# A change to a kernel

A Trainium2 kernel in raw Bass. Each change is traced through the code before it is run; then its result is given, and at the end why.

## The inputs

From the reference program:

~~~python
D_MODEL = 1024
BATCH = 1
SEQ = 512
DEPTH = 2
DEC_BATCH = 8
DEC_SEQ = 4
PAST_LEN = 2048
PAGE_SIZE = 128
N_MIXERS = 2
N_NSA = (DEPTH + 1) // 2
N_GDN = DEPTH // 2
MEM_LEN = 256
HEAD_DIM = 64
NSA_HEADS = 12
NSA_KV_HEADS = 2
NSA_GROUP = NSA_HEADS // NSA_KV_HEADS
NSA_WIDTH = NSA_HEADS * HEAD_DIM
NSA_KV_COLS = NSA_KV_HEADS * HEAD_DIM
CMP_STRIDE = 16
CMP_BLOCK = 2 * CMP_STRIDE
CMP_HIDDEN = 128
SLC_BLOCK = 64
SLC_TOPN = 16
WINDOW = 512
SLC_QBLOCK = 64
WIN_QBLOCK = 128
GDN_HEADS = 6
GDN_DK = 128
GDN_DV = 128
GDN_WIDTH = GDN_HEADS * GDN_DV
GDN_CONV = 4
GDN_CONV_CH = 2 * GDN_HEADS * GDN_DK + GDN_HEADS * GDN_DV
GDN_CHUNK = 64
XA_HEADS = 4
XA_DIM = 64
XA_WIDTH = XA_HEADS * XA_DIM
MIX_WIDTH = NSA_WIDTH + XA_WIDTH
NSA_MIX_IN = NSA_WIDTH + 6 * NSA_KV_COLS + 3 * NSA_HEADS
NSA_IN = NSA_MIX_IN + XA_WIDTH
GDN_MIX_IN = GDN_CONV_CH + GDN_WIDTH + 2 * GDN_HEADS
GDN_IN = GDN_MIX_IN + XA_WIDTH
D_FF = 4 * D_MODEL
NORM_EPS = 1e-6
L2_EPS = 1e-6
NEG_INF = -1e30
~~~

The reference program's inputs, by name, type and shape:

~~~text
x_prompt: float32 [1, 512, 1024]
x_sample: float32 [8, 4, 1024]
mem_prompt: float32 [1, 256, 1024]
cache_nsa_kv: float32 [160, 128, 1, 4, 2, 64]
cache_nsa_win: float32 [8, 1, 512, 2, 2, 64]
state_gdn_s: float32 [8, 1, 6, 128, 128]
state_gdn_conv: float32 [8, 1, 3, 2304]
cache_mem_kv: float32 [8, 2, 256, 2, 4, 64]
page_table: int32 [8, 16]
norm_mix_g: float32 [2, 1024]
norm_mem_g: float32 [2, 1024]
w_mem_kv: float32 [2, 1024, 512]
nsa_w_in: float32 [1, 1024, 1828]
cmp_pe_k: float32 [1, 32, 64]
cmp_w1_k: float32 [1, 32, 64, 128]
cmp_w2_k: float32 [1, 128, 64]
cmp_pe_v: float32 [1, 32, 64]
cmp_w1_v: float32 [1, 32, 64, 128]
cmp_w2_v: float32 [1, 128, 64]
gdn_w_in: float32 [1, 1024, 3340]
gdn_conv_w: float32 [1, 4, 2304]
gdn_a_log: float32 [1, 6]
gdn_dt_bias: float32 [1, 6]
gdn_norm_g: float32 [1, 128]
w_out: float32 [2, 1024, 1024]
norm_ffn_g: float32 [2, 1024]
w_up: float32 [2, 1024, 4096]
w_down: float32 [2, 4096, 1024]
final_norm_g: float32 [1024]
~~~

## The kernel

This version passes the check below. Parts that the changes do not touch are left out, as marked.

~~~python
from contextlib import ExitStack
import numpy as np
import concourse.bass as bass
from concourse import mybir
F32 = mybir.dt.float32
I32 = mybir.dt.int32
ALU = mybir.AluOpType
ACT = mybir.ActivationFunctionType
AX = mybir.AxisListType
P = 128
D = 1024
KT = D // P
TP, NS, DT = 512, 8, 4
TS = NS * DT
TT_ = TP + TS
# ... lines 16 to 22 left out
NCP = TP // 16 - 1
# ... lines 24 to 27 left out
GH = 6
# ... lines 29 to 31 left out
NSA_T, GDN_T = 15, 27
# ... lines 33 to 35 left out
XQ1, BA, GQ, GK, GV, GZ = 0, 2, 3, 9, 15, 21
# ... lines 37 to 43 left out
COMMON = Table(("ident", P), ("ones", P), ("g_mix", 2, KT), ("g_mem", 2, KT), ("g_ffn", 2, KT), ("g_fin", KT),
               ("pe", 2, 16), ("w2", 2, HD), ("conv_w", 18, 4), ("g_o", 1), ("a_log", GH), ("dt_bias", GH),
               ("eps", 1), ("one", 1))
PROMPT_T = Table(("dist", TP), ("cdist", 4, NCP), ("cvis", 4), ("nslope", 12))
# ... lines 48 to 79 left out
def build(nc, x_in, mem_in, w_in, common_in, prompt_in, sample_in, gdn_in, pages_in, win_in, mcache_in, conv_in,
          state_in, table_in, y_out, kv_out, win_out, conv_out_p, conv_out_s, state_out_p, state_out_s, mem_out):
    with ExitStack() as ctx:
        sem = lambda name: ctx.enter_context(nc.semaphore(name))
        TOTAL = 53060
        sbuf = ctx.enter_context(nc.sbuf_tensor("sbuf", [P, TOTAL], F32))
        pages_sb = ctx.enter_context(nc.sbuf_tensor("page_table", [1, NS * NPAGE], I32))
        psum = ctx.enter_context(nc.psum_tensor("psum", [P, 8, 512], F32))
        bank = lambda b: psum[:, b, :]
# ... lines 89 to 92 left out
        _, C = top.table(COMMON)
# ... lines 94 to 105 left out
        mixT = hT
# ... lines 107 to 134 left out
        CX = NKV * TP // 16 + 2
# ... lines 136 to 140 left out
        s_sb = [a.take(4, TP) for _ in range(2)] + [None]
        vn = view(ring[3][:, 1024:2048], 2, 4, P)
        a = free()
        qs = [ring[3][:, 0:TP], ring[3][:, TP:2 * TP], a.take(TP)]
        prompt_ap, PT = a.table(PROMPT_T)
        s_sb[2] = a.take(4, TP)
# ... lines 147 to 185 left out
        gproj = a.take(GDN_T, TT_)
# ... lines 187 to 207 left out
        cacc = gdn_b.take(2, TP)
# ... lines 209 to 222 left out
        sg = [view(t.rearrange("p s v -> p (s v)"), 2, 4, P) for t in sg] + \
             [gproj[:, GK + 2 * i:GK + 2 * i + 2, 0:TP].rearrange("p c (s v) -> p c s v", s=4) for i in range(3)]
# ... lines 225 to 265 left out
        cn_sq, cn_ss, cn_std, cn_rec, cn_bc, cn_ready = map(sem, ("cn_sq", "cn_ss", "cn_std", "cn_rec", "cn_bc",
                                                                  "cn_ready"))
# ... lines 268 to 306 left out
        ident, ones = C["ident"], C["ones"]
        block = ctx.enter_context(nc.Block())
        @block.sync
        def _(sp):
# ... lines 311 to 330 left out
            def sequence(s):
                at = [sp.value_load(pages_sb[0:1, s * NPAGE + p:s * NPAGE + p + 1], min_val=0, max_val=NPHYS - 1)
                      for p in range(NPAGE)]
                def pages(to, cols, landed):
                    for p in range(NPAGE):
                        sp.dma_start(to[s % 2][:, p, :],
                                     pages_in[bass.ds(at[p], 1), :, cols].rearrange("a p n -> (a p) n"))\
# ... lines 338 to 422 left out
        ident, ones = C["ident"], C["ones"]
# ... lines 424 to 459 left out
        def compressed_first(pe):
            pe.wait_ge(hid_ready, 1)
            for kv in range(NKV):
                pe.matmul(bank(7)[64 * kv:64 * kv + 64, 0:NCB], C["w2"][:, 0, :], chid[:, 0, kv, 0:NCB],
                          start=True, stop=True)
            for kv in range(NKV):
                last = pe.matmul(bank(7)[0:NCB, P + 64 * kv:P + 64 * kv + 64], chid[:, 1, kv, 0:NCB], C["w2"][:, 1, :],
                                 start=True, stop=True)
            last.then_inc(kvc_done, 1)
        def chunks_of_prompt(dve):
            dve.wait_ge(act_out, CV + 1)
            for kind in range(2):
                for kv in range(NKV):
                    src_ = proj[64 * kv:64 * kv + 64, CK + kind, 0:TP].rearrange("p (c l two) -> p two l c", two=2, l=8)
                    for two in range(2):
                        dve.tensor_copy(xtp[64 * two:64 * two + 64, kind, :, 32 * kv:32 * kv + 32], src_[:, two, :, :])
                last = dve.tensor_copy(xtp[:, kind, :, 64:66],
                                       C["pe"][:, kind, :].rearrange("p (half l) -> p l half", half=2))
# ... lines 478 to 485 left out
        def pe_nsa_prompt(pe):
# ... lines 487 to 491 left out
            pe.transpose(bank(0)[0:TS, 192:228], proj[0:36, GT, TP:TT_], ident[0:36, 0:36])
# ... lines 493 to 497 left out
            for kv in range(NKV):
                mm(bank(6)[64 * kv:64 * kv + 64, 0:NCP], C["w2"][:, 0, :], phid[:, 0, kv, 0:NCP], start=True, stop=True)
            for kv in range(NKV):
                last = mm(bank(7)[0:NCP, 64 * kv:64 * kv + 64], phid[:, 1, kv, 0:NCP], C["w2"][:, 1, :],
# ... lines 502 to 557 left out
        def act_nsa_prompt(act, own):
# ... lines 559 to 576 left out
            def queries(g):
                if g >= 3:
                    act.wait_ge(ps_done, 2 * scored(g - 3))
                f(qs[g % 3], proj[:, Q0 + g, 0:TP], ACT.Copy, scale=HD ** -0.5).then_inc(qs_ready, 1)
# ... lines 581 to 611 left out
        def dve_nsa_prompt(dve, own):
            tt, ts, stt = dve.tensor_tensor, dve.tensor_scalar, dve.scalar_tensor_tensor
# ... lines 614 to 616 left out
            def biased(n):
# ... lines 618 to 623 left out
                for r in range(4):
                    if r == 2:
                        dve.wait_ge(ps_done, 2 * n + 2)
                    stt(out=s[:, r, 0:nk], in0=PT["dist"][:, TP - nk:TP], scalar=slope(r % 2), in1=bank(r)[:, 0:nk],
                        op0=ALU.mult, op1=ALU.add)
                for kv in range(NKV):
                    last = stt(out=sc[:, kv, 0:NCP], in0=PT["cdist"][:, qt, :], scalar=slope(kv),
# ... lines 631 to 646 left out
            def output(n):
                dve.wait_ge(po_done, n + 1)
                g, qt = unit(n)
                dve.tensor_copy(mixT[:, g, P * qt:P * (qt + 1)], bank(7)[:, 0:P]).then_inc(prompt_done, 1)
# ... lines 651 to 659 left out
        def pe_nsa_sample(pe):
# ... lines 661 to 675 left out
            def compressed(s):
                pe.wait_ge(hid_ready, s + 1)
                for kv in range(NKV):
                    mm(bank(6)[64 * kv:64 * kv + 64, 0:NCB], C["w2"][:, 0, :], chid[:, 0, kv, 0:NCB],
                       start=True, stop=True)
                for kv in range(NKV):
                    last = mm(bank(6)[0:NCB, P + 64 * kv:P + 64 * kv + 64], chid[:, 1, kv, 0:NCB], C["w2"][:, 1, :],
# ... lines 683 to 691 left out
            def scores(s):
# ... lines 693 to 696 left out
                pg, kn = page_kv[s % 2], slice(TP + DT * s, TP + DT * (s + 1))
# ... lines 698 to 816 left out
        def dve_nsa_sample(dve, own):
            tt, ts = dve.tensor_tensor, dve.tensor_scalar
            own(dve.memset(qb, 0.0))
            def queries(s):
                if s:
                    dve.wait_ge(sc_done, s)
                kn = slice(TP + DT * s, TP + DT * (s + 1))
# ... lines 824 to 833 left out
            for s in range(NS):
# ... lines 835 to 893 left out
                for kv in range(NKV):
                    r = slice(64 * kv, 64 * kv + 64)
                    last = dve.tensor_copy(mixT[r, 0:NG, TP + DT * s:TP + DT * (s + 1)],
                                           bank(0)[r, 32 * kv:32 * kv + 24].rearrange("p (g t) -> p g t", g=NG))
                last.then_inc(seq_done, 1)
        CHUNKS = [(P, slice(P * i, P * (i + 1)), 3, 3) for i in range(4)] + [(TS, slice(TP, TT_), 1, 0)]
# ... lines 900 to 904 left out
        def lengths(pe, c):
            if c == 0:
                pe.wait_ge(gexp_pre, 1)
            pe.wait_ge(cn_sq, c + 1)
            for ci, (R, cols, _, _) in enumerate(CHUNKS):
                at = 5 * GH * (c // GH) + GH * ci + c % GH
                last = pe.matmul(bank(7)[0:R, at:at + 1], sq[:, c % 2, cols], ones[:, 0:1], start=True, stop=True)
            last.then_inc(cn_ss, 1)
        def gate_inputs(pe):
            pe.wait_ge(act_out, evac_base["gdn_in"] + BA + 1)
            for j in range(4):
                pe.transpose(bank(7)[:, 304 + 16 * j:316 + 16 * j], gproj[0:12, BA, P * j:P * (j + 1)], ident[0:12, 0:12])
            pe.transpose(bank(7)[0:TS, 368:380], gproj[0:12, BA, TP:TT_], ident[0:12, 0:12]).then_inc(ba_done, 1)
# ... lines 918 to 925 left out
        def gates_act(act, own):
            f = act.activation
            act.wait_ge(gate_pre, 1)
            own(f(nea, C["a_log"], ACT.Exp))
            own(f(spl, spl, ACT.Exp, scale=-1.0))
            f(spl, spl, ACT.Ln, bias=C["one"])
# ... lines 932 to 940 left out
        def gates_dve(dve, own):
# ... lines 942 to 945 left out
            dve.tensor_tensor(a_, a_, C["dt_bias"].unsqueeze(1).to_broadcast([P, 5, GH]), ALU.add).then_inc(ban_read, 1)
# ... lines 947 to 975 left out
        def output_sums(pe, ci, to):
            pe.wait_ge(cn_sq, 2 * GH + ci + 1)
            R = CHUNKS[ci][0]
# ... lines 979 to 981 left out
        def spread_prompt(pe, c):
            pe.wait_ge(cn_rec, 1)
            if c >= 2:
                pe.wait_ge(cn_ready, c - 1)
            for ci, (R, cols, _, _) in enumerate(CHUNKS[0:4]):
                last = pe.matmul(bank(c % 2)[:, cols], rinv[:, ci, c:c + 1].to_broadcast([P, P]), ident,
# ... lines 988 to 996 left out
        def pe_gdn(pe):
# ... lines 998 to 1008 left out
            def running_sums(ci):
                R = CHUNKS[ci][0]
# ... lines 1011 to 1016 left out
            for ci, (R, cols, squares, merges) in enumerate(CHUNKS):
                kT = lambda h: gproj[:, GK + h, cols]
                qT = lambda h: gproj[:, GQ + h, cols]
# ... lines 1020 to 1030 left out
                for x, (h0, h1) in enumerate(HALVES):
                    for h in range(h0, h1):
                        y = slice(P * (h - h0), P * (h - h0 + 1))
                        pe.transpose(bank(BC[x])[0:R, y], kT(h), ident)
                        last = pe.transpose(bank(BD[x])[0:R, y], gproj[:, GV + h, cols], ident)
# ... lines 1036 to 1135 left out
            pe.wait_ge(cn_ready, GH + 1)
        def column_squares(act, first, tiles, src_):
            for c in tiles:
                if c >= 2:
                    act.wait_ge(cn_ss, first + c - 1)
                act.activation(sq[:, c % 2, :], src_(c), ACT.Square).then_inc(cn_sq, 1)
        def act_gdn(act, own):
            f = act.activation
            n = [Inverse(), Inverse()]
            def decays(ci):
                R = CHUNKS[ci][0]
# ... lines 1147 to 1151 left out
            def output_squares(ci):
                R, cols = CHUNKS[ci][0:2]
                act.wait_ge(oc_ready, min(2 * ci + 2, 9))
                act.wait_ge(kq_done, 2 * ci + 2)
                f(view(osq[:, 0:GH * R], GH, R), mixT[:, 0:GH, cols], ACT.Square).then_inc(cn_sq, 1)
            decays(0)
            act.wait_ge(bexp_ready, 1)
            for ci, (R, cols, squares, merges) in enumerate(CHUNKS):
# ... lines 1160 to 1192 left out
                if R == P:
# ... lines 1194 to 1196 left out
                    for x in range(2):
                        act.wait_ge(oc_done, 2 * ci + x + 1)
                        out(x, mixT[:, :, cols], BB, P).then_inc(oc_ready, 1)
# ... lines 1200 to 1213 left out
                f(mixT[:, 0:GH, cols], view(bank(5)[:, 0:GH * TS], GH, TS), ACT.Copy).then_inc(oc_ready, 1)
# ... lines 1215 to 1219 left out
        def conv_tile(dve, own, c):
            w, x, acc = C["conv_w"], gproj[:, GQ + c, 0:TP], cacc[:, c % 2, :]
# ... lines 1222 to 1224 left out
            dve.tensor_copy(cout_p[:, c, :], gproj[:, GQ + c, TP - 3:TP])
            own(dve.tensor_scalar(acc, x, w[:, c, 3:4], None, ALU.mult))
            for i in range(1, 4):
                last = dve.scalar_tensor_tensor(out=acc[:, i:TP], in0=x[:, 0:TP - i], scalar=w[:, c, 3 - i:4 - i],
                                                in1=acc[:, i:TP], op0=ALU.mult, op1=ALU.add)
# ... lines 1230 to 1232 left out
        def conv_samples(dve, own, part):
# ... lines 1234 to 1238 left out
            new = gproj[:, GQ + c0:GQ + c1, TP:TT_].rearrange("p c (s t) -> p c s t", s=NS)
# ... lines 1240 to 1242 left out
            wi = lambda i, n: bcast(C["conv_w"][:, c0:c1, i], P, c1 - c0, NS, n)
# ... lines 1244 to 1251 left out
        def dve_gdn(dve, own):
            tt, ts, stt = dve.tensor_tensor, dve.tensor_scalar, dve.scalar_tensor_tensor
# ... lines 1254 to 1257 left out
            def decay_rows(ci):
                R, U = CHUNKS[ci][0], GC["cum" if ci < 4 else "cum_s"]
# ... lines 1260 to 1264 left out
            def exponents(ci):
                R, MASK = CHUNKS[ci][0], GC["mask" if ci < 4 else "mask_s"]
                dve.wait_ge(gc_done, ci + 1)
                for x, (h0, h1) in enumerate(HALVES):
                    for h in range(h0, h1):
                        last = stt(out=dec[0:R, h, 0:R], in0=bank(BD[x])[0:R, R * (h - h0):R * (h - h0 + 1)],
                                   scalar=gcn[0:R, ci, h:h + 1], in1=MASK[0:R, 0:R], op0=ALU.subtract,
                                   op1=ALU.subtract)
                last.then_inc(gc_ready, 1)
            exponents(0)
            for ci, (R, cols, squares, merges) in enumerate(CHUNKS):
                heads = lambda t, k=3: t[0:R, 0:R].unsqueeze(1).to_broadcast([R, k, R])
                half = lambda t, x: t[0:R, HALVES[x][0]:HALVES[x][1], 0:R]
                from_bank = lambda pair, x, width=R: view(bank(pair[x])[0:R, 0:3 * width], 3, width)
                dve.wait_ge(dexp_ready, ci + 1)
                dve.wait_ge(kq_done, 2 * ci + 2)
                for x, (h0, h1) in enumerate(HALVES):
                    for h in range(h0, h1):
                        stt(out=bm[0:R, h, 0:R], in0=bank(BA_[x])[0:R, R * (h - h0):R * (h - h0 + 1)],
                            scalar=br2[0:R, ci, h:h + 1], in1=dec[0:R, h, 0:R], op0=ALU.mult, op1=ALU.mult)
                    if x and ci:
                        last = stt(out=rinv[:, ci - 1, :], in0=bank(BB[1])[:, 3 * P:3 * P + GH], scalar=1.0 / P,
                                   in1=qn[:, ci - 1, :], op0=ALU.mult, op1=ALU.add)
                        if ci == 4:
                            last.then_inc(cn_var, 1)
                    tt(half(qd, x), from_bank(BB, x), half(dec, x), ALU.mult).then_inc(bm_ready, 1)
                for x in range(2):
                    dve.wait_ge(bm_ready, 2 * ci + x + 1)
                    tt(half(pw, x), half(bm, x), heads(GC["diag"]), ALU.mult)
                for x in range(2):
                    dve.wait_ge(tr_done, 2 * ci + x + 1)
                    own(tt(half(pwt, x), from_bank(BA_, x), heads(GC["diag_t"]), ALU.mult))
                    tt(half(tt_, x), half(pwt, x), heads(ident), ALU.add).then_inc(inv_dve[x], 1)
                    n[x].dve += 1
                    dve.tensor_copy(half(qt_, x), from_bank(BB, x)).then_inc(qt_ready, 1)
                def beta_values(x):
                    dve.wait_ge(kv_done, 2 * ci + x + 1)
                    h0, h1 = HALVES[x]
                    for h in range(h0, h1):
                        last = ts(vb[0:R, h, :], bank(BD[x])[0:R, P * (h - h0):P * (h - h0 + 1)], br[0:R, ci, h:h + 1],
                                  None, ALU.mult)
                    last.then_inc(vb_ready, 1)
                def decayed_queries():
                    return tt(qg[:, :, 0:R], gproj[:, GQ:GQ + GH, cols], egr[:, :, 0:R], ALU.mult)
                def add(t, pair, x):
                    return tt(half(t, x), half(t, x), from_bank(pair, x), ALU.add)
                for k in range(squares):
                    if k < squares - 1:
                        for x in range(2):
                            n[x].pe += 2
                            dve.wait_ge(inv_pe[x], n[x].pe)
                            dve.tensor_copy(half(pwt, x), from_bank(BB, x))
                    for x in range(2):
                        n[x].pe += 1 if k < squares - 1 else 2
                        dve.wait_ge(inv_pe[x], n[x].pe)
                        dve.wait_ge(inv_dve[x], n[x].dve)
                        if k == squares - 1 and merges:
                            tt(half(pw, x), half(bm, x), heads(GC["off"][:, 0, :], 3), ALU.mult)
                        add(tt_, BC, x).then_inc(inv_dve[x], 1)
                        n[x].dve += 1
                    if k < squares - 1:
                        beta_values(k)
                if not merges:
                    beta_values(0)
                    beta_values(1)
                    own(decayed_queries())
                else:
                    decayed_queries()
                for k in range(merges):
                    if k == 1:
                        decay_rows(ci + 1)
                    for x in range(2):
                        n[x].pe += 2 if k else 3
                        dve.wait_ge(inv_pe[x], n[x].pe)
                        dve.wait_ge(inv_dve[x], n[x].dve)
                        if k < merges - 1:
                            tt(half(pw, x), half(bm, x), heads(GC["off"][:, k + 1, :], 3), ALU.mult)
                        add(tt_, BC, x).then_inc(inv_dve[x], 1)
                        n[x].dve += 1
                        if k < merges - 1:
                            add(tn, BB, x).then_inc(inv_dve[x], 1)
                            n[x].dve += 1
                if R == P:
                    exponents(ci + 1)
                    for x, (h0, h1) in enumerate(HALVES):
                        dve.wait_ge(sup_mm, 2 * ci + x + 1)
                        for h in range(h0, h1):
# ... lines 1352 to 1360 stand in the diff
                dve.tensor_copy(qt_[TS:2 * TS, :, 0:TS], ident[TS:2 * TS, TS:2 * TS].unsqueeze(1)
                                .to_broadcast([TS, GH, TS]))
                dve.wait_ge(nwt_ready, 2 * ci + 2)
                def state_rows(h):
                    if h >= 2:
                        dve.wait_ge(vns_done, h - 1)
                    frames = wq[:, h % 2, :].rearrange("p (s c) -> p s c", s=NS)
                    for at, t in ((0, nwt), (TS, qg)):
                        last = dve.tensor_copy(frames[:, :, at:at + DT], t[:, h, 0:TS].rearrange("p (s t) -> p s t", s=NS))
                    last.then_inc(wq_ready, 1)
                state_rows(0)
                state_rows(1)
                for h in range(GH):
                    dve.wait_ge(vns_ready, h + 1)
                    tt(vx, vo[0:TS, h % 2, :].unsqueeze(1).to_broadcast([R, NS, P]), bcast(GC["seq"][0:R, :], R, NS, P),
                       ALU.mult).then_inc(vx_ready, 1)
                    if h + 2 < GH:
                        state_rows(h + 2)
# ... lines 1379 to 1386 stand in the diff
            dve.wait_ge(cn_ss, 2 * GH + 1)
            stt(out=rinv[0:TS, 4, :], in0=bank(2)[0:TS, 0:GH], scalar=1.0 / P, in1=qn[0:TS, 4, :], op0=ALU.mult,
                op1=ALU.add).then_inc(cn_var, 1)
            dve.wait_ge(cn_std, 2)
            dve.reciprocal(rinv[0:TS, 4, :], rinv[0:TS, 4, :]).then_inc(cn_rec, 1)
            dve.wait_ge(cn_bc, GH + 1)
            tt(x, x, view(bank(2)[:, TS:TS * (GH + 1)], GH, TS), ALU.mult).then_inc(cn_ready, 1)
        @block.tensor
        def _(pe):
            mm = pe.matmul
            def square_sums(n, k, at=None):
                at = k if at is None else at
                pe.wait_ge(sq_ready, at + n * KT + 1)
                for half in range(2):
                    last = mm(both(3)[:, half, :], ones, halves_of(sq[:, k % 2, :])[:, half, :],
                              start=k == 0, stop=k == KT - 1)
                last.then_inc(sq_used, 1)
            def gemm(name, ktiles, rhs, inputs=None, norm=None, after=None):
                wb, tiles, eb = wbase[name], TILES[name], evac_base[name]
                evac = act_out if name in ("nsa_in", "up0", "gdn_in", "up1") else dve_out
                per = 8 if ktiles == KT else 2
                def tile(i, j, t):
                    if not isinstance(t, int) or t >= 2:
                        pe.wait_ge(evac, eb + t - 1)
                    elif name[:4] == "down":
                        pe.wait_ge(act_out, evac_base[f"up{name[4]}"] + 31 + t)
                    for k in range(ktiles):
                        hp = j // 2 if ktiles == KT else 2 * j + k // 16
                        slot = (wb + hp) % 4
                        if (ktiles == KT and j % 2 == 0 and k == 0) or (ktiles != KT and k % 16 == 0):
                            pe.wait_ge(in_panel[slot], 16 * (panel_uses(slot, wb + hp) + i))
                        if ktiles == KT:
                            lhs = view(ring[slot], KT, 256)[:, k, P * (j % 2):P * (j % 2 + 1)]
                        else:
                            lhs = view(ring[slot], 16, P)[:, k % 16, :]
                        if inputs and j == 0:
                            pe.wait_ge(inputs[0], inputs[1] + k + 1)
                        for half in range(2):
                            last = mm(both(j % 2)[:, half, :], lhs, halves_of(rhs(k))[:, half, :],
                                      start=k == 0, stop=k == ktiles - 1)
                    last.then_inc(pe_out, 1)
                first = 1 if norm else 0
                trips = tiles // per if tiles >= 2 * per and not after else 0
                for t in range(per * first if trips else 0):
                    tile(0, t, t)
                    if t:
                        square_sums(norm, t - 1)
                if trips:
                    with pe.Fori(first, trips) as i:
                        for j in range(per):
                            tile(i, j, i * per + j)
                            if norm:
                                square_sums(norm, (j - 1) % 2 + 2, i * per + j - 1)
                for t in range(trips * per, tiles):
                    tile(t // per, t % per, t)
                    if after:
                        after(t)
                    if norm and t:
                        square_sums(norm, t - 1)
                if norm:
                    square_sums(norm, KT - 1)
            def memory_sums():
                pe.wait_ge(in_common, 16)
                pe.wait_ge(mem_sq, KT)
                for k in range(KT):
                    last = mm(bank(0)[:, 0:MEM], ones, sqm[:, k, :], start=k == 0, stop=k == KT - 1)
                last.then_inc(mem_ss, 1)
            def memory_kv():
                for l in range(2):
                    pe.wait_ge(memn_ready, KT * (l + 1))
                    pe.wait_ge(in_panel[2 * l], 16)
                    wk, wv = view(ring[2 * l], KT, MEM), view(ring[2 * l + 1], KT, MEM)
                    for hp in range(2):
                        for k in range(KT):
                            last = mm(bank(1 + 2 * l)[:, MEM * hp:MEM * (hp + 1)], wk[:, k, P * hp:P * (hp + 1)],
                                      memn[:, l, k, :], start=k == 0, stop=k == KT - 1)
                    last.then_inc(pe_out, 1)
                    pe.wait_ge(in_panel[2 * l + 1], 16)
                    for m in range(2):
                        for k in range(KT):
# ... lines 1467 to 1469 left out
            def memory_attention(l):
                pr, xq = (proj, gproj)[l], (XQ0, XQ1)[l]
# ... lines 1472 to 1563 left out
            gemm("out0", KT, lambda k: mixT[:, k, :] if k < 6 else proj[:, XQ0 + k - 6, :], norm=1)
# ... lines 1565 to 1568 left out
            gemm("out1", KT, lambda k: mixT[:, k, :] if k < 6 else gproj[:, XQ1 + k - 6, :], norm=3)
# ... lines 1570 to 1572 left out
        def _(act):
            own = Chain(act, chain_act)
            f = act.activation
            def norm(n):
# ... lines 1577 to 1587 left out
                f(halves_of(rstd), both(3), ACT.Sqrt, bias=C["eps"], scale=1.0 / D).then_inc(std_ready, 1)
            def convolved(t):
                c = t - GQ - CONV
                if c == 12:
                    act.wait_ge(conv_acc, 13)
                    f(gproj[:, GQ:GQ + 12, TP:TT_], sconv[0][0].rearrange("p c s t -> p c (s t)"), ACT.Silu)\
                        .then_inc(conv_done, 1)
                if 0 <= c < 18:
                    act.wait_ge(conv_acc, conv_count(c))
                    f(gproj[:, GQ + c, 0:TP], cacc[:, c % 2, :], ACT.Silu).then_inc(conv_done, 1)
                if c == 18:
                    act.wait_ge(conv_acc, 20)
                    f(gproj[:, GV:GV + 6, TP:TT_], sconv[1][0].rearrange("p c s t -> p c (s t)"), ACT.Silu)\
                        .then_inc(conv_done, 1)
            def copy_out(name, dst, after):
                for t in range(TILES[name]):
                    act.wait_ge(pe_out, obase[name] + t + 1)
                    gate = name == "gdn_in" and t >= GZ
# ... lines 1606 to 1617 left out
            def memory_norm():
# ... lines 1619 to 1622 left out
                f(rstdm, bank(0)[:, 0:MEM], ACT.Sqrt, bias=C["eps"], scale=1.0 / D).then_inc(mem_std, 1)
# ... lines 1624 to 1654 left out
            def gdn_steps():
                memory = memory_attention(1)
                def after(t):
# ... lines 1658 to 1663 left out
                    if LENGTHS <= t < LENGTHS + GH:
                        c = 2 * (t - LENGTHS)
                        act.wait_ge(conv_done, 13)
                        column_squares(act, 0, range(c, c + 2), lambda c: gproj[:, GQ + c, :])
# ... lines 1668 to 1683 left out
            copy_out("gdn_in", gproj, gdn_steps())
# ... lines 1685 to 1693 left out
        def _(dve):
            own = Chain(dve, chain_dve)
            tt, ts, stt = dve.tensor_tensor, dve.tensor_scalar, dve.scalar_tensor_tensor
            def norm(n, gain):
                dve.wait_ge(std_ready, n + 1)
                own(dve.reciprocal(rstd, rstd))
                for k in range(KT):
                    stt(out=hT[:, k, :], in0=xT[:, k, :], scalar=gain[:, k:k + 1], in1=rstd, op0=ALU.mult,
# ... lines 1702 to 1707 left out
            def memory_kv():
                dve.wait_ge(mem_std, 1)
                own(dve.reciprocal(rstdm, rstdm))
                for l in range(2):
                    for k in range(KT):
                        stt(out=memn[:, l, k, :], in0=memT[:, k, :], scalar=C["g_mem"][:, l, k:k + 1], in1=rstdm,
                            op0=ALU.mult, op1=ALU.mult).then_inc(memn_ready, 1)
            def memory_attention(l):
                b = mb[l]
                pr, xq = (proj, gproj)[l], (XQ0, XQ1)[l]
                own(dve.memset(b["qm"], 0.0))
                dve.wait_ge(act_out, evac_base[("nsa_in", "gdn_in")[l]] + xq + 2)
                for hp in range(2):
                    for hh in range(2):
# ... lines 1722 to 1724 left out
                        last = dve.tensor_copy(dst[:, :, at:at + DT],
                                               pr[r, xq + hp, TP:TT_].rearrange("p (s t) -> p s t", s=NS))
# ... lines 1727 to 1740 left out
                def output(n):
# ... lines 1742 to 1745 left out
                    else:
                        for hh in range(2):
                            r = slice(64 * hh, 64 * hh + 64)
                            o = bank(6)[r, 0:P].rearrange("p (h s c) -> p h s c", h=2, s=NS)
                            last = dve.tensor_copy(
                                pr[r, xq:xq + 2, TP:TT_].rearrange("p h (s t) -> p h s t", s=NS),
# ... lines 1752 to 1785 left out
            norm(0, C["g_mix"][:, 0, :])
# ... lines 1787 to 1797 left out
            norm(1, C["g_ffn"][:, 0, :])
            residual("down0")
            norm(2, C["g_mix"][:, 1, :])
# ... lines 1801 to 1803 left out
            norm(3, C["g_ffn"][:, 1, :])
            residual("down1")
            norm(4, C["g_fin"])
def constants():
# ... lines 1808 to 1813 left out
    d = ar(P)[:, None] + TP - P - ar(TP)[None]
# ... lines 1815 to 1838 left out
    own = ar(NSLC // 2)[None] + NSLC // 2 * (ar(P)[:, None] // ROWS)
# ... lines 1840 to 1857 left out
def kernel(**inputs):
# ... lines 1859 to 1863 left out
    cols = lambda x: x.T.reshape(KT, P, -1).transpose(1, 0, 2)
# ... lines 1865 to 1871 left out
    c["g_o"] = a["gdn_norm_g"][0][:, None]
# ... lines 1873 to 1900 left out
    arrays = dict(
        x=np.concatenate([cols(a["x_prompt"][0]), cols(a["x_sample"].reshape(TS, D))], 2),
        mem=cols(a["mem_prompt"][0]), w=panels, common=pack(COMMON, c), prompt=pack(PROMPT_T, c),
# ... lines 1904 to 1924 left out
    new = kvr[TP:, 4:6].reshape(NS, DT, 2, NKV, HD)
# ... lines 1926 to 1928 left out
    res = (y[:TP][None], y[TP:].reshape(NS, DT, D), kvr[:TP, 0:4][None, :, None], kvr[TP:, 0:4].reshape(NS, DT, 1, 4, NKV, HD),
           kvr[:TP, 4:6][None, None], np.concatenate([old[:, DT:], new], 1)[:, None],
# ... lines 1931 to 1935 left out
~~~

## The check

Each version is built for the chip and then run in the instruction-level simulator with its race detector on. The run must end, and the outputs must be finite and agree with the reference within bounds. A version can fail by a data race, a semaphore race, a deadlock, NaN or inf, wrong values, a read of memory that it has not written, or a refusal by the build. The simulator fills memory that was never written with NaN and refuses most reads of bytes that still belong to an earlier tile.

## Change 1, to the kernel above

~~~diff
--- before.py
+++ after.py
@@ -1352,9 +1352,6 @@
                             last = stt(out=st_p[:, h, :], in0=st_p[:, h, :], scalar=egt[:, ci, h:h + 1],
                                        in1=bank(BC[x])[:, P * (h - h0):P * (h - h0 + 1)], op0=ALU.mult, op1=ALU.add)
                         last.then_inc(sup_done, 1)
-                    dve.wait_ge(cn_sq, 2 * GH + ci + 1)
-                    x = mixT[:, 0:GH, cols]
-                    stt(out=x, in0=x, scalar=C["g_o"], in1=gproj[:, GZ:GZ + GH, cols], op0=ALU.mult, op1=ALU.mult)
                     continue
                 dve.wait_ge(cn_std, 1)
                 dve.reciprocal(rinv[:, 0:4, :], rinv[:, 0:4, :]).then_inc(cn_rec, 1)
@@ -1379,8 +1376,10 @@
                     dve.wait_ge(sdec_ready, h + 1)
                     dve.wait_ge(snew_mm, h + 1)
                     tt(sg[h], sg[h], view(banks(6, 2), 2, 4, P), ALU.add).then_inc(snew_ready, 1)
+                    x = mixT[:, h, 0:TP]
+                    stt(out=x, in0=x, scalar=C["g_o"], in1=gproj[:, GZ + h, 0:TP], op0=ALU.mult, op1=ALU.mult)
                     dve.wait_ge(cn_bc, h + 1)
-                    tt(mixT[:, h, 0:TP], mixT[:, h, 0:TP], bank(h % 2), ALU.mult).then_inc(cn_ready, 1)
+                    tt(x, x, bank(h % 2), ALU.mult).then_inc(cn_ready, 1)
             x = mixT[:, 0:GH, TP:TT_]
             dve.wait_ge(cn_sq, 2 * GH + 5)
             stt(out=x, in0=x, scalar=C["g_o"], in1=gproj[:, GZ:GZ + GH, TP:TT_], op0=ALU.mult, op1=ALU.mult)
~~~

### Trace

1. The hunks in order.
 - Hunk 1 removes from the R == P branch (ci = 0..3) a DVE wait on `cn_sq` at 2·GH+ci+1 = 13..16 and one in-place `stt` per chunk on `mixT[:, 0:GH, cols]`, gated by `g_o` and `gproj` tiles GZ..GZ+5.
 - Hunk 2 adds, per head h = 0..5 in the sample tail, an in-place `stt` on `x = mixT[:, h, 0:TP]` (128 × 512) with `gproj[:, GZ + h, 0:TP]`.
 - The normalising `tt` with `bank(h % 2)` keeps its place and now names `x`. No semaphore is added.

2. Is every element still gated once? The old code covered 6 heads × 4 chunks of 128 columns, in four instructions. The new code covers 6 heads × 512 columns, in six. For h = 0 the gate is tile 21, for h = 5 tile 26, as before. The product (o·g_o·z)·spread keeps its order of factors, so values agree if each read sees the finished write.

3. Operand legality. The `stt` has two SBUF tensors starting at partition 0, a [P, 1] scalar `C["g_o"]`, and an SBUF output of 512 fp32. Both inputs start in the same quadrant, so the two-input hang clause is not met. The names `x`, `h`, `GZ` and `C` exist. Each later `x = mixT[:, 0:GH, TP:TT_]` rebinds before use.

4. Does dropping the `cn_sq` wait let DVE overwrite `mixT` while ACT still squares it? ACT writes chunk ci into `mixT` (`oc_ready`), then `f(view(osq...), mixT[:, 0:GH, cols], ACT.Square).then_inc(cn_sq, 1)`. PE's `output_sums` waits `cn_sq` at 13, 14, 15, 16 for ci = 0..3, and DVE reads the sums in bank BB[1] at ci = 1..4, after `kq_done` 2·ci+2, when it forms `rinv[:, ci - 1, :]`. At ci = 4 that op increments `cn_var`, and DVE then passes `dve.wait_ge(cn_std, 1)` before the h loop. PE's call site for `output_sums` and ACT's wait on `cn_var` are left out; the sums that DVE consumes depend on the squares all the same, so nothing printed shows the old wait to be needed here.

5. Are the gate values ready? The producer is the `copy_out` path for t >= GZ, whose body is left out. The new read is later on the same DVE queue than the removed one. The `sg` tiles that alias `gproj` are GK+0..GK+5 = 9..14, not 21..26, so the state updates in this loop do not reach the gate.

6. The neighbours of the new `stt` on DVE. Trip h = 0:
 - `tt(sg[0], ...).then_inc(snew_ready, 1)`;
 - `stt(out=x, in0=x, ...)`, with no `then_inc`, not wrapped in `own`;
 - `dve.wait_ge(cn_bc, 1)`;
 - `tt(x, x, bank(0), ALU.mult)`.
 The `tt` reads the 512 columns that the `stt` directly in front of it writes. Does any wait between them cover the `stt`'s completion?

7. The only candidate is `cn_bc`, raised for PE's spread. `spread_prompt(0)` waits `cn_rec` 1, raised by the reciprocal before the h loop, so `cn_bc` can reach 1 before the `stt` has even issued. Trip h = 3: `spread_prompt(3)` waits `cn_ready` at c−1 = 2, raised by the `tt` of h = 1, so it says nothing about the `stt` of h = 3. Trip h = 5 waits `cn_ready` 4, the `tt` of h = 3. In no trip does the wait depend on that trip's `stt`.

8. Does queue order suffice? The Trainium skill's VectorE page says the pipeline drain does not make a same-engine read-after-write safe: a consumer directly behind its producer was measured reading the tail stale, and a semaphore or an intervening DVE op removes that. A wait is handled by the sequencer and is no such op. The kernel itself orders such pairs: `own(tt(half(pwt, x), ...))` before `tt_` reads `pwt`, the self-wait on `bm_ready` before `pw` reads `bm`, and `own(dve.reciprocal(rstd, rstd))` before `rstd` is used.

9. How was the old pair covered? The chunk 3 `stt` was followed by all of ci = 4, with DVE increments such as `bm_ready` and waits on them, before the normalising `tt`. The sample `stt` below has a later `stt` with `cn_var` and a wait on `cn_std` 2 before its own `tt`. The moved `stt` has nothing comparable.

10. Could something hang first? The new op adds no wait, and the removed one took no increment with it. `cn_ready`, `cn_bc` and `snew_ready` counts are unchanged.

11. Weighing: the fault is an unordered write and read of `mixT[:, h, 0:TP]` by two adjacent DVE instructions, in all six trips and on every schedule. The race detector should report it before values are compared. A data race is expected.

Verdict before the run: it fails with a data race (chance of passing: 5 in 100).

### Result

The version failed with a data race.

~~~text
RaceCondition: Single-core race (core 0)
READ(sbuf) without proper synchronization with prior op WRITE(sbuf) which is DVE instruction #1293, but this READ is only synchronized with DVE instructions through #1289.
Prior Instruction I-12166 : DVE TensorScalarPtr out=[dt.float32@sbuf_set+4911:[[53060, 128], [1, 512]]] in=[dt.float32@sbuf_set+4911:[[53060, 128], [1, 512]], dt.float32@sbuf_set+544:[[53060, 128], [1, 1]], dt.float32@sbuf_set+28879:[[53060, 128], [1, 512]]] op0=AluOpType.mult reverse0=False op1=AluOpType.mult reverse1=False apply_transpose=False is_tensor_scalar_addr=False is_scalar_tensor_tensor=True is_tensor_tensor_scan=False negate_second_output=False 
Current Instruction I-12168 : DVE TensorTensor wait:S[cn_bc]>=1 out=[dt.float32@sbuf_set+4911:[[53060, 128], [1, 512]]] in=[dt.float32@sbuf_set+4911:[[53060, 128], [1, 512]], dt.float32@psum_set:[[4096, 128], [1, 512]]] op=AluOpType.mult  update:S[cn_ready]++1
~~~

## Trying a fix

Steps 6 to 8 found this: DVE write #1293 (I-12166) is the new gating `stt` at h = 0; I-12168, the normalising `tt`, waits only `cn_bc` 1 and knows DVE through #1289. Each trip needs a same-engine completion wait after its `stt`; `own` supplies it.

~~~diff
--- before.py
+++ after.py
@@ -1378,5 +1378,5 @@
                     tt(sg[h], sg[h], view(banks(6, 2), 2, 4, P), ALU.add).then_inc(snew_ready, 1)
                     x = mixT[:, h, 0:TP]
-                    stt(out=x, in0=x, scalar=C["g_o"], in1=gproj[:, GZ + h, 0:TP], op0=ALU.mult, op1=ALU.mult)
+                    own(stt(out=x, in0=x, scalar=C["g_o"], in1=gproj[:, GZ + h, 0:TP], op0=ALU.mult, op1=ALU.mult))
                     dve.wait_ge(cn_bc, h + 1)
                     tt(x, x, bank(h % 2), ALU.mult).then_inc(cn_ready, 1)
~~~

The body of `own` is not printed, but existing pairs such as `pwt` and `rstd` use it between a DVE write and its next read, so it likely adds an increment and a wait on a DVE-only semaphore. That covers all six trips, waits on no other engine and leaves the `cn_` counts alone. The remaining risk is a second fault, hidden so far, from the dropped `cn_sq` waits; `cn_std` 1 likely orders the ACT squares before the gating, so a pass is expected. Chance of passing: 90 in 100.

The patched version passed the check.

The pass confirms that `own` orders the `stt` before the `tt`, and that in this check no second fault shows with the `cn_sq` waits gone; the patched version was not run on a chip. It cures the fault and keeps the whole change. DVE gives up only going on to the `cn_bc` wait before the `stt` completes. What `own` does was inferred from its uses, since its body is left out. No other printed pair needs mending.

## Why change 1 failed

The deciding rule is in the Trainium skill's VectorE page: the pipeline drain does not make a same-engine read-after-write safe. One case measured there on trn2 copies only the tail of the tile just written; this `tt` reads from the first column, so stale values on a chip are not shown (not run).

Before the change, DVE's own increments and waits in the chunk loop, such as those on `bm_ready`, stood between the two.

The trace in hindsight. Steps 6 to 8 decided it, and they hold. Recounted: the removed `cn_sq` waits are at 13 to 16; `spread_prompt(3)` waits `cn_ready` 2 and c = 5 waits 4, the updates of h = 1 and h = 3; the gates are tiles 21 to 26 against the `sg` alias at 9 to 14. The failing run shows only the pair at h = 0; the other five trips rest on the code. Steps 4 and 5 left open ACT's wait on `cn_var` and the writer of the gate tiles; the patched version, which keeps the removed waits out and the moved read in, settles both for this check.

To carry over. When a VectorE operation, in place or not, stands directly in front of another that reads its result, check that a wait between them depends on the first one's completion, or that an explicit drain stands between them; a wait on another engine's semaphore that can be met earlier does not order them.
